# A change to a kernel

A Trainium2 kernel in raw Bass. Each change is traced through the code before it is run; then its result is given, and at the end why.

## The inputs

From the reference program:

~~~python
D_MODEL = 1024
BATCH = 1
SEQ = 512
DEPTH = 2
CHUNK = 64
Q_BLOCK = 128
EPS = 1e-6
ML_HEADS = 4
ML_HD = 256
ML_W = ML_HEADS * ML_HD
ML_CONV = 4
GLA_HEADS = 4
GLA_DK = 64
GLA_DV = 128
GLA_WK = GLA_HEADS * GLA_DK
GLA_W = GLA_HEADS * GLA_DV
GLA_RANK = 16
GLA_TAU = 16.0
DSA_HEADS = 4
DSA_HD = 128
DSA_W = DSA_HEADS * DSA_HD
IDX_HEADS = 8
IDX_DIM = 64
TOPK_MAX = 256
REL_BUCKETS = 32
REL_MAX_DIST = 128
D_MIX = ML_W + GLA_W + DSA_W
COLUMN_LAYOUT = (
    ('ml_q', ML_W), ('ml_k', ML_W), ('ml_v', ML_W), ('ml_o', ML_W), ('ml_z', ML_W),
    ('ml_i', ML_HEADS), ('ml_f', ML_HEADS),
    ('gla_q', GLA_WK), ('gla_k', GLA_WK), ('gla_v', GLA_W), ('gla_a', GLA_RANK), ('gla_r', GLA_W),
    ('dsa_q', DSA_W), ('dsa_k', DSA_W), ('dsa_v', DSA_W), ('dsa_z', DSA_W),
    ('idx_q', IDX_HEADS * IDX_DIM), ('idx_k', IDX_DIM), ('idx_w', IDX_HEADS),
)
N_IN = sum(width for _, width in COLUMN_LAYOUT)
DEPTH_2 = 1
RWKV_HEAD_DIM = 64
DECAY_LORA = 64
N_DIR = 2
def setup_inputs(seed=0):
    out = dict(first_inputs(seed))
    for name, value in second_inputs(seed + 1).items():
        if name != "x":
            out[name + "_2"] = value
    return out
def setup_inputs(seed=0):
    import zlib
    import numpy as np
    out = dict(_drawn_inputs(seed))
    spreads = {}
    factors = {'ml_conv_b': 6.492,
     'ml_b_i': 64.0,
     'ml_norm_g': 3.843,
     'gla_b_a': 8.0,
     'gla_norm_g': 6.122,
     'dsa_q_g': 8.0,
     'dsa_k_g': 8.0,
     'rel_bias': 5.349,
     'rwkv_w2_2': 22.35,
     'rwkv_a2_2': 8.0,
     'rwkv_k_k_2': 16.924,
     'rwkv_k_a_2': 3.056,
     'rwkv_ln_w_2': 15.224,
     'rwkv_ln_b_2': 64.0,
     'da_lq2_2': 3.403,
     'da_lk2_2': 6.97,
     'da_subln_w_2': 12.445,
     'norm_ple_2': 200.0,
     'da_lq1_2': 3.726,
     'da_lk1_2': 3.182,
     'norm_ffn_2': 3.507,
     'rwkv_r_k_2': 3.645}
    for name, (base, spread) in spreads.items():
        noise = np.random.default_rng([zlib.crc32(name.encode()), seed]).standard_normal(out[name].shape)
        drawn = base * np.exp(spread * noise) if base else spread * noise
        out[name] = jnp.asarray(drawn.astype(out[name].dtype))
    for name, factor in factors.items():
        out[name] = (out[name] * factor).astype(out[name].dtype)
    return out
~~~

## The kernel

This version passes the check below. Parts that the changes do not touch are left out, as marked.

~~~python
from contextlib import ExitStack, contextmanager
import math
import concourse.bass as bass
from concourse import mybir
F32 = mybir.dt.float32
F32R = mybir.dt.float32r
ALU = mybir.AluOpType
ACT = mybir.ActivationFunctionType
AX_X = mybir.AxisListType.X
P = 128
S = 512
T = S // P
# ... lines 13 to 15 left out
CHUNK = 64
PER_HEADS = 4
AHEAD_AT = 4
NCH = S // CHUNK
# ... lines 20 to 49 left out
for _n, _w in (("ident", 128), ("ones", 128), ("halves", 128), ("causal", 128), ("chunk_incl_f", 128),
# ... lines 51 to 60 left out
        self.eng, self.sem, self.n = eng, sem, 0
# ... lines 62 to 67 left out
def stage(nc, *names):
    STAGES[0] += 1
    sems = {n: nc.alloc_semaphore(name=f"{n}_{STAGES[0]}") for n in names}
# ... lines 71 to 74 left out
def by_tile(x):
# ... lines 76 to 93 left out
def turns(n):
    for _ in range(n):
        yield
# ... lines 97 to 103 left out
def product_stage(nc, m, weights, units, splits=(), all_first=False, side=None, banks=NB, norm=None, begun=None, begun_split=NSPLIT, ahead=(), late=(), held=(), stores=(), scaled=None, arrive=(), arrivals=None, constants=()):
# ... lines 105 to 113 left out
    bank, before, last_in = [], [], {}
    for u in units:
        for n, _ in enumerate(u["jobs"]):
# ... lines 117 to 131 left out
    side = side or Side([], *[(lambda eng, sem: iter(())) for _ in range(3)])
    loads = norm or ()
    with stage(nc, *side.names, *(arrivals.names if arrivals else ()), "loaded", "xn_ready", "mm_ready", "tile_free", "granule_used", "act_evac", "dve_evac", "dve_own", "high_ready", "low_ready", "x_high", "late", "stored",
# ... lines 135 to 139 left out
        def _(sp):
# ... lines 141 to 167 left out
        def _(pe):
            g = 0
            beside = side.tensor(pe, sem)
            for u, unit in enumerate(units):
                for n in range(unit["granules"]):
# ... lines 173 to 180 left out
                    if unit.get("by_tile"):
# ... lines 182 to 217 left out
            for _ in beside:
                pass
        @block.scalar
        def _(act):
# ... lines 222 to 262 left out
            for _ in beside:
                pass
        @block.gpsimd
        def _(pool):
# ... lines 267 to 276 left out
        def _(dve):
            own = Chain(dve, sem["dve_own"])
            if arrivals:
                for _ in arrivals.vector(dve, sem):
                    pass
            beside = side.vector(dve, sem)
            if scaled:
# ... lines 284 to 298 left out
                for _ in lead:
# ... lines 300 to 314 left out
            for _ in beside:
# ... lines 316 to 349 left out
def head_norms(nc, m, items, width, post, rs, eps=None):
    with stage(nc, "sq_ready", "sum_ready", "log_ready", "rstd_ready", "tile_done", "dve_own") as (block, sem):
        g = len(items[0])
        @block.scalar
        def _(act):
# ... lines 355 to 366 left out
        def _(pe):
# ... lines 368 to 373 left out
        def _(dve):
# ... lines 375 to 379 left out
def norm_side(m, name, items, width, post, squares, rs, bank, starts, ready, order):
    sq, total, log, rstd, own_n = (f"{name}_{n}" for n in ("sq", "sum", "log", "rstd", "own"))
# ... lines 382 to 452 left out
def arrival_sides(m, name, bank, gain, xn, squares):
    done, high, low, sq, added, total, log, rstd = (f"{name}_{n}" for n in ("xn", "high", "low", "sq", "added", "sum", "log", "rstd"))
# ... lines 455 to 503 left out
    nothing = lambda eng, sem: iter(())
    return Side([], nothing, lead_scalar, lead_vector), Side([done, high, low, sq, added, total, log, rstd], tensor, scalar, nothing)
def renormalise_side(m, name, gain, xn, at, inner, jobs):
    done, high, low = (f"{name}_{n}" for n in ("again", "again_high", "again_low"))
# ... lines 508 to 535 left out
def scaled_side(m, name, bank, ends, counts, gain, xn, keep=None, loads=0):
    sq, taken, pair, total, log, rstd, done, high, low = (f"{name}_{n}" for n in ("sq", "taken", "pair", "sum", "log", "rstd", "xn", "high", "low"))
# ... lines 538 to 709 left out
def mlstm_gates(m, bank, jobs_before_qk, dve_base=0):
# ... lines 711 to 757 left out
    def tensor(pe, sem):
# ... lines 759 to 761 left out
        for j in range(T):
            last = pe.matmul(m.ps[:, bank, j * ML_H:(j + 1) * ML_H], u[:, j * P:(j + 1) * P], m.ident[0:ML_H, 0:ML_H],
# ... lines 764 to 783 left out
def mlstm_side(m, after, act_jobs, dve_jobs, flips=0):
# ... lines 785 to 946 left out
def gla_side(m, banks, qkv_jobs, act_jobs):
# ... lines 948 to 954 left out
    def tensor(pe, sem):
# ... lines 956 to 961 left out
        for i in range(2):
            pe.wait_ge(sem["scaled"], 2 * i + 2)
            for t in range(T):
                ins = pe.transpose(AB[i][:, t * P:(t + 1) * P], k[:, i, t * P:(t + 1) * P], m.ident)
            ins.then_inc(sem["gla_tr_ready"], 1)
        def chunk_pair(r):
            for c in range(2 * r, min(2 * r + 2, NCH - 1)):
# ... lines 969 to 982 left out
        def read(c):
            pe.wait_ge(sem["state_ready"], c)
            for h in range(GLA_H):
                up = 64 * (h % 2)
                ins = pe.matmul(o[h][:, c * CHUNK:(c + 1) * CHUNK], state[up:up + 64, c % 4, h // 2, :],
                                q[up:up + 64, h // 2, c * CHUNK:(c + 1) * CHUNK], start=False, stop=(c == NCH - 1))
# ... lines 989 to 1007 left out
        for r in range(1, NCH // 2):
# ... lines 1009 to 1012 left out
        read(NCH - 1)
# ... lines 1014 to 1021 left out
    def vector(dve, sem):
# ... lines 1023 to 1046 left out
        for h in range(GLA_H):
            dve.wait_ge(sem["attn_ready"], h + 1)
            dve.tensor_tensor(by_tile(attn[:, h, :]), by_tile(o[h]), four(m.chunk_incl_f), ALU.mult).then_inc(sem["attn_masked"], 1)
        for r in range(NCH // 2):
            dve.wait_ge(sem["kv_ready"], min(2 * r + 2, NCH - 1))
            for c in range(2 * r, min(2 * r + 2, NCH - 1)):
# ... lines 1053 to 1073 left out
            own.wait()
            dve.tensor_tensor(m.yT[:, 8 + h, :], x, m.yT[:, 8 + h, :], ALU.mult).then_inc(sem["gla_out"], 1)
    def scalar(act, sem):
        own = Chain(act, sem["gla_act"])
        yield
        for i in range(2):
            act.wait_ge(sem["gla_abs_ready"], i + 1)
            own.op(act.activation(ek[:, i, :], ek[:, i, :], ACT.Exp, scale=-1.0))
        own.wait()
        for i in range(2):
            act.activation(ek[:, i, :], ek[:, i, :], ACT.Ln, bias=1.0).then_inc(sem["gla_log_ready"], 1)
        yield
        for i in range(2):
            act.wait_ge(sem["gla_cum_ready"], i + 1)
            act.activation(ek[:, i, :], eq[:, i, :], ACT.Exp, scale=-1.0 / 16).then_inc(sem["gla_exp_ready"], 1)
            act.wait_ge(sem["gla_exp_ready"], 2 * i + 1)
            act.activation(eq[:, i, :], eq[:, i, :], ACT.Exp, scale=1.0 / 16).then_inc(sem["gla_exp_ready"], 1)
        yield
        for i in range(2):
            act.wait_ge(sem["gla_tr_ready"], i + 1)
            act.activation(ktok[:, i, :], AB[i], ACT.Copy).then_inc(sem["copied"], 1)
        yield from turns(6)
        act.wait_ge(sem["read_done"], NCH - 1)
        for h in range(GLA_H):
            act.activation(z[:, h % 2, :] if h < 2 else ek[:, h % 2, :], o[h], ACT.Square).then_inc(sem["gla_sq"], 1)
        yield
        for h in range(GLA_H):
            if h % 2 == 0:
                yield
            act.wait_ge(sem["gla_sum"], h + 1)
            act.activation(m.gla_rs[:, h, :], AB[h % 2], ACT.Ln, bias=m.eps, scale=1.0 / 128).then_inc(sem["gla_log"], 1)
        yield
        act.wait_ge(sem["gla_log"], GLA_H)
        for h in range(GLA_H):
            act.activation(m.gla_rs[:, h, :], m.gla_rs[:, h, :], ACT.Exp, scale=-0.5).then_inc(sem["gla_rstd"], 1)
    return Side(["gla_z_ready", "gla_abs_ready", "gla_log_ready", "gla_cum_ready", "gla_exp_ready", "scaled", "gla_tr_ready", "gla_act", "gla_dve",
                 "copied", "attn_ready", "attn_masked", "kv_ready", "state_ready", "read_done", "gla_sq", "gla_sum",
                 "gla_log", "gla_rstd", "gla_out"], tensor, scalar, vector)
# ... lines 1112 to 1117 stand in the diff
    q, k = m.dsa_q, m.dsa_k
    qg, kg = m.c1("dsa_qg", 1), m.c1("dsa_kg", 1)
    def post(dve, own, i, x, rstd):
        own.op(dve.scalar_tensor_tensor(out=x, in0=x, scalar=(qg if i < DSA_H else kg), in1=rstd, op0=ALU.mult, op1=ALU.mult))
    def ready(act, sem, i):
        act.wait_ge(sem["act_evac"], q_jobs + i + 1)
    return norm_side(m, "qk", [[q[:, h, :]] for h in range(DSA_H)] + [[k[:, h, :]] for h in range(DSA_H)], 128, post,
                     m.rs, m.dsa_norm_rs, bank, [start + n for n in range(2 * DSA_H)],
                     ready, [i for h in range(DSA_H) for i in (h, DSA_H + h)])
def index_side(m, banks, turn_bank, start, base=0, constants_in=0):
    off = m.dsa_off
    steps = [(t, h) for t in range(1, T) for h in range(IDX_H)]
    R = len(banks)
    def tensor(pe, sem):
        yield from turns(2 * start + 1)
        if constants_in:
            pe.wait_ge(sem["late"], 16 * constants_in)
        pe.wait_ge(sem["act_evac"], base + 5)
        for j in range(T):
            ins = pe.matmul(m.ps[:, turn_bank, j * IDX_H:(j + 1) * IDX_H], m.gate_rows[:, j * P:(j + 1) * P],
                            m.ident[32:64, 52:52 + IDX_H], start=True, stop=True)
        ins.then_inc(sem["weights_turned"], 1)
        for n, (t, h) in enumerate(steps):
            lo = 64 * (h % 2)
            if n >= R:
                pe.wait_ge(sem["relu_ready"], n - R + 1)
            pe.matmul(m.ps[:, banks[n % R], 0:(t + 1) * P], m.idx_q[lo:lo + 64, h // 2, t * P:(t + 1) * P],
                      m.idx_k[lo:lo + 64, 0:(t + 1) * P], start=True, stop=True).then_inc(sem["idx_ready"], 1)
            if n % R == R - 1:
                yield from turns(2)
    def scalar(act, sem):
        yield from turns(start)
        for n, (t, h) in enumerate(steps):
            act.wait_ge(sem["idx_ready"], n + 1)
            if n >= 4:
                act.wait_ge(sem["taken"], n - 3)
            act.activation(m.tmp[:, n % 4, 0:(t + 1) * P], m.ps[:, banks[n % R], 0:(t + 1) * P], ACT.Relu).then_inc(sem["relu_ready"], 1)
            if n % R == R - 1:
# ... lines 1156 to 1206 left out
def dsa_side(m, banks):
# ... lines 1208 to 1212 left out
    def tensor(pe, sem):
        yield
        for g in range(N + 4):
# ... lines 1216 to 1224 left out
            if 0 <= n < N:
# ... lines 1226 to 1229 left out
                for j in range(t + 1):
                    ins = pe.transpose(tbank[:, j * P:(j + 1) * P], m.rs[:, n % 2, j * P:(j + 1) * P], m.ident)
# ... lines 1232 to 1320 left out
def rwkv_keys_side(m, banks, base=0):
# ... lines 1322 to 1326 left out
    def vector(dve, sem):
        own = Chain(dve, sem["keys_own"])
        yield from turns(3)
        for d, (sg, a, cum, ex, ex_in, ex_neg) in enumerate(temps):
# ... lines 1331 to 1335 left out
            else:
                total = chunked(cum)[:, :, CHUNK - 1:CHUNK].broadcast_to([P, NCH, CHUNK])
# ... lines 1338 to 1412 left out
    def tensor(pe, sem):
# ... lines 1414 to 1426 left out
        for t in range(T):
            pe.wait_ge(sem["clamped"], t + 1)
            for i in range(4):
                ins = pe.transpose(m.ps[:, banks[t], i * P:(i + 1) * P], v[:, i, t * P:(t + 1) * P], m.ident)
# ... lines 1431 to 1437 left out
def every(mask):
    return mask.rearrange("p (a n) -> p a n", a=1).broadcast_to([P, NCH, CHUNK])
# ... lines 1440 to 1445 left out
class Way:
    def __init__(self, m, d):
        self.d, self.bank = d, 4 * d
        mats = m.rw_mats[:, 8 * d:8 * d + 8, :]
        self.AT, self.BT, self.M, self.MT, self.MbT, self.MkT, _, self.T1 = (mats[:, n, :] for n in range(8))
# ... lines 1451 to 1458 left out
        self.bet_t, self.kha_t = by_tile(mats[:, 6, :]), by_tile(tok[:, 3, :])
# ... lines 1460 to 1474 left out
    def at(self, n):
        return n if self.d == 0 else NCH - 1 - n
# ... lines 1477 to 1496 left out
def rwkv_stage(nc, m, ahead):
    ways = [Way(m, 0), Way(m, 1)]
    ch = chunked
    PER = 4
# ... lines 1501 to 1505 left out
    with stage(nc, "dve_own", "pool_own", "lora_ready", "turn_ready", "sig_ready", "gs_ready", "s_ready", "yi_ready", "yi_taken",
# ... lines 1507 to 1509 left out
        def _(sp):
            for g, (name, value) in enumerate((("pz_ready1", PER), ("yh_ready0", PER), ("yh_ready0", PER))):
# ... lines 1512 to 1516 left out
        def _(pe):
# ... lines 1518 to 1546 left out
            def turned_inverse(w):
                for j in range(T):
                    ins = pe.transpose(bank(w, 3)[:, j * P:(j + 1) * P], w.M[:, j * P:(j + 1) * P], m.ident)
                return ins
            def transposed(w):
                for x in range(NCH):
# ... lines 1553 to 1561 left out
            def turn(i, n):
                w, x = ways[n % 2], n // 2
                for t in range(T):
                    ins = pe.transpose(m.ps[:, 2, t * P:(t + 1) * P], (w.kap_of, w.bet_of, w.kha_of)[x](i)[:, t * P:(t + 1) * P], m.ident)
# ... lines 1566 to 1575 left out
            def walk(i, n):
                if n == 1:
                    pe.wait_ge(sem["gh_taken0"], 2 * i + 2)
                    pe.wait_ge(sem["gh_taken1"], 2 * i + 2)
                else:
                    pe.wait_ge(sem["s_ready"], 12 * i + 2 * (n - 1))
                for w in ways:
                    x = g_place(w.at(n))
                    for hh in range(2):
                        lo = 256 + 128 * (n % 2) + 64 * w.d
                        ins = pe.matmul(m.ps[HALF[hh], 6, lo:lo + 64], w.g[HALF[hh], x:x + 64], w.state(m, n)[HALF[hh], :],
                                        start=True, stop=True)
                ins.then_inc(sem["gs_ready"], 1)
            def walk_out(i):
# ... lines 1590 to 1592 left out
                for n in range(1, NCH):
                    for w in ways:
                        c = w.at(n)
                        for hh in range(2):
                            ins = pe.matmul(m.ps[HALF[hh], 6, c * 64:c * 64 + 64], w.state(m, n)[HALF[hh], :],
                                            w.rho[i % 2][HALF[hh], pair_place(c):pair_place(c) + 64], start=(n == 1 and w.d == 0),
                                            stop=(n == NCH - 1 and w.d == 1))
                ins.then_inc(sem["yi_ready"], 1)
            def beside(i, slot):
                more = i + 1 < PER
# ... lines 1603 to 1622 left out
                if i and 1 <= slot <= 6:
                    walk(i - 1, slot)
# ... lines 1625 to 1643 left out
            for i in range(PER):
                more = i + 1 < PER
# ... lines 1646 to 1678 left out
                    beside(i, 2 * n - 1)
                for w in ways:
                    pe.wait_ge(sem[f"mt_ready{w.d}"], (LAST + 1) * (i + 1))
                    pe.wait_ge(sem[f"bv_copied{w.d}"], i + 1)
                    pe.wait_ge(sem[f"tok_ready{w.d}"], 3 * i + 1)
                    for j in range(T):
                        for h, p in QUADS:
                            x = 2 * j + p
                            ins = pe.matmul(m.ps[HALF[p], w.bank + h, j * P:j * P + P],
                                            w.MT[HALF[h], 64 * x:64 * x + 64], w.cat[HALF[h], x, :], start=True, stop=True)
                    ins.then_inc(sem[f"pz_ready{w.d}"], 1)
                for w in ways:
                    pe.wait_ge(sem[f"pz_copied{w.d}"], i + 1)
                    pe.wait_ge(sem[f"mb_masked{w.d}"], i + 1)
                    pe.wait_ge(sem[f"tok_ready{w.d}"], 3 * i + 2)
                    if w.d == 0:
                        pe.wait_ge(sem["tok_ready1"], 3 * i + 3)
                    elif i:
                        pe.wait_ge(sem["yi_taken"], i)
                    for t in range(T):
                        for p, hh in QUADS:
                            out = m.ps[HALF[hh], w.bank + 2 + p, :].rearrange("q (x n) -> q x n", x=2)[:, :, 64 * turn_of(t):64 * turn_of(t) + 64]
                            ins = pe.matmul(out, w.nPZ[HALF[p], at_slot(hh, t), 0:64], w.MbT_bet(p, hh, t), start=True, stop=True)
                    ins.then_inc(sem[f"rg_ready{w.d}"], 1)
                for w in ways:
                    pe.wait_ge(sem[f"mk_masked{w.d}"], i + 1)
                    pe.wait_ge(sem[f"tok_ready{w.d}"], 3 * i + 3)
                    for t in range(T):
                        values = [m.rw_vtok[HALF[p], t, i * P + 64 * hh:i * P + 64 * hh + 64] for p, hh in QUADS]
                        for (p, hh), v in zip(QUADS, values):
                            pe.matmul(m.ps[HALF[hh], w.bank + p, t * 64:t * 64 + 64], v,
                                      w.MkT[HALF[p], 256 * hh + 64 * turn_of(t):256 * hh + 64 * turn_of(t) + 64], start=True, stop=False)
                        for p, hh in QUADS:
                            pe.matmul(m.ps[HALF[hh], w.bank + p, t * 64:t * 64 + 64], w.nPZ[HALF[p], at_slot(hh, t), 64:P],
                                      w.MbT[HALF[p], 256 * hh + 64 * turn_of(t):256 * hh + 64 * turn_of(t) + 64], start=False, stop=True)
                        for (p, hh), v in zip(QUADS, values):
                            pe.matmul(m.ps[HALF[hh], w.bank + p, 256 + t * 64:320 + t * 64], w.kha_t[HALF[p], t, HALF[hh]], v,
                                      start=True, stop=False)
                        for p, hh in QUADS:
# ... lines 1718 to 1723 stand in the diff
                for w, src in zip(ways, (m.ps[:, 2, :], m.ps[:, 7, :])):
                    act.wait_ge(sem["lora_ready"], 4 * (i - 1) + 2 * x + w.d + 1)
                    act.activation((w.sg, w.a)[x], src, ACT.Sigmoid,
                                   bias=m.c2(("w0", "a0")[x], 8)[:, 4 * w.d + i:4 * w.d + i + 1]).then_inc(sem["sig_ready"], 1)
            def exponentials(i, w):
                act.wait_ge(sem[f"ex_ready{w.d}"], i)
                act.activation(w.ex_in, w.cum, ACT.Exp, scale=-RATE).then_inc(sem[f"exp_ready{w.d}"], 1)
                act.activation(w.ex_neg, w.cum, ACT.Exp, scale=RATE).then_inc(sem[f"exp_ready{w.d}"], 1)
                act.activation(w.sg, w.ex, ACT.Exp, scale=-RATE).then_inc(sem[f"exp_ready{w.d}"], 1)
            def turned(i, n):
                w, x = ways[n % 2], n // 2
                act.wait_ge(sem["turn_ready"], 6 * i + n + 1)
                src = by_tile(m.ps[:, 2, :])
                if x == 0:
                    dst = w.cat[:, :, 0:64].rearrange("p (h t) n -> p h t n", h=2)
                    src = src.rearrange("p t (h n) -> p h t n", h=2)
                else:
                    dst = (w.bet_t, w.kha_t)[x - 1]
                act.activation(dst, src, ACT.Copy).then_inc(sem[f"tok_ready{w.d}"], 1)
            def keyed_values(i, w):
                act.wait_ge(sem[f"bv_ready{w.d}"], i + 1)
                dst = w.cat[:, :, 64:P].rearrange("q (j a) n -> q a j n", a=2)
                src = m.ps[:, w.bank + 2:w.bank + 4, 0:256].rearrange("q a (j n) -> q a j n", n=CHUNK)
                act.activation(dst, src, ACT.Copy).then_inc(sem[f"bv_copied{w.d}"], 1)
            def both_halves(w, dst):
                src = m.ps[:, w.bank + 2:w.bank + 4, :].rearrange("p a (t x n) -> p x (a t) n", x=2, n=CHUNK)
                return act.activation(dst.rearrange("p x (c n) -> p x c n", n=CHUNK), src, ACT.Copy)
            def beside(i, slot):
                more = i + 1 < PER
                if slot in (0, 2, 4, 6, 8):
                    turned(i, slot // 2)
                if slot == 9:
                    turned(i, 5)
                if slot in (1, 3) and more:
                    sigmoids(i + 1, slot // 2)
                if slot in (5, 7):
                    keyed_values(i, ways[(slot - 5) // 2])
                if slot in (7, 8) and more:
                    exponentials(i + 1, ways[slot - 7])
            def ahead_high(part):
                act.wait_ge(sem["ahead0_loaded"], 16)
                act.activation(m.wh[:, AHEAD_AT % NSPLIT, part], m.raw[:, AHEAD_AT % NRAW, part], ACT.Copy).then_inc(sem["high_ready"], 1)
            for i in range(PER):
                for w in ways:
                    act.wait_ge(sem[f"at_ready{w.d}"], i + 1)
                    both_halves(w, w.AT_MbT).then_inc(sem[f"at_copied{w.d}"], 1)
                for w in ways:
                    act.wait_ge(sem[f"bt_ready{w.d}"], i + 1)
                    both_halves(w, w.BT_MkT).then_inc(sem[f"bt_copied{w.d}"], 1)
                for n in range(1, LAST + 1):
                    for w in ways:
                        act.wait_ge(sem[f"xt_ready{w.d}"], (LAST + 1) * i + n)
                        act.activation(w.MT, m.ps[:, w.bank + 3, :], ACT.Copy).then_inc(sem[f"mt_ready{w.d}"], 1)
                    beside(i, 2 * n - 2)
                    beside(i, 2 * n - 1)
                for w in ways:
                    act.wait_ge(sem[f"pz_ready{w.d}"], i + 1)
                    act.activation(w.nPZ, m.ps[:, w.bank:w.bank + 2, :].rearrange("p a (t n) -> p (a t) n", n=P), ACT.Copy,
                                   scale=-1.0).then_inc(sem[f"pz_copied{w.d}"], 1)
                for w in ways:
                    act.wait_ge(sem[f"r_taken{w.d}"], i + 1)
                    if i == 0:
                        act.wait_ge(sem["r_taken1"], 1)
                    if i + 1 < PER:
                        g = w.g.rearrange("q (p n) -> q p n", p=2)
                        act.activation(g, m.ps[:, w.bank + 2:w.bank + 4, 256:S], ACT.Copy).then_inc(sem[f"g_copied{w.d}"], 1)
                y = m.rw_y[:, i, :].rearrange("q (t p n) -> q p t n", p=2, n=64)
                if i + 1 == PER:
                    ahead_high(slice(S, GRAN))
# ... lines 1793 to 1803 stand in the diff
            own = Chain(pool, sem["pool_own"])
            def carried(i):
                eye4 = m.eye64.rearrange("q (c n) -> q c n", c=1).broadcast_to([P, NCH, 64])
                for w in ways:
                    pool.wait_ge(sem[f"g_copied{w.d}"], i + 1)
                    pool.tensor_tensor(ch(w.g), ch(w.g), eye4, ALU.add).then_inc(sem[f"gh_taken{w.d}"], 1)
                for w in ways:
                    el = m.rw_el[:, i % 2, w.d, :].rearrange("q (t p n) -> q p t n", p=2, n=1).broadcast_to([P, 2, T, 64])
                    h = w.h.rearrange("q (p t n) -> q p t n", p=2, n=64)
                    pool.wait_ge(sem[f"h_copied{w.d}"], i + 1)
                    pool.tensor_tensor(h, h, el, ALU.mult).then_inc(sem[f"gh_taken{w.d}"], 1)
            def sums(i, w):
                pool.wait_ge(sem[f"scan_ready{w.d}"], i)
                if w.d == 0:
                    pool.tensor_tensor(w.sg, w.cum, w.sg, ALU.subtract).then_inc(sem["ex_ready0"], 1)
                else:
                    total = ch(w.cum)[:, :, CHUNK - 1:CHUNK].broadcast_to([P, NCH, CHUNK])
                    own.op(pool.tensor_tensor(ch(w.ex), total, ch(w.cum), ALU.subtract))
                    own.wait()
                    pool.tensor_tensor(w.cum, w.ex, w.sg, ALU.add).then_inc(sem["ex_ready1"], 1)
            def rates(i, w):
                kd = m.rw_kds[:, i, :] if w.d == 0 else m.rw_kd1
                pool.wait_ge(sem["sig_ready"], 4 * (i - 1) + 3 + w.d)
                own.op(pool.tensor_scalar(kd, w.a, m.c2("k_a", 4)[:, i:i + 1], m.cols[:, 24 + i:25 + i], ALU.mult, ALU.add))
                own.wait()
                own.op(pool.tensor_tensor(kd, kd, m.rw_u[:, 4 + i, :], ALU.mult))
                pool.tensor_tensor(w.a, w.a, m.rw_kk[:, i, :], ALU.mult).then_inc(sem[f"rate_ready{w.d}"], 1)
            def keys(i, w):
                kd = m.rw_kds[:, i, :] if w.d == 0 else m.rw_kd1
                pool.wait_ge(sem[f"exp_ready{w.d}"], 3 * i)
                pool.wait_ge(sem[f"tok_ready{w.d}"], 3 * i)
                own.wait()
                pool.tensor_tensor(w.kha, kd, w.ex_neg, ALU.mult).then_inc(sem[f"kha_ready{w.d}"], 1)
            pool.wait_ge(sem["rest_ready"], 1)
            for i in range(PER):
                if i:
                    carried(i - 1)
                for w in ways:
                    pool.wait_ge(sem[f"bt_copied{w.d}"], i + 1)
# ... lines 1843 to 1846 left out
                if i + 1 < PER:
# ... lines 1848 to 1860 left out
        def _(dve):
# ... lines 1862 to 1875 left out
            def walk(i, n):
                dve.wait_ge(sem["gs_ready"], 6 * i + n)
                for w in ways:
                    c = w.at(n)
                    lo, x = 256 + 128 * (n % 2) + 64 * w.d, place(c)
                    dve.scalar_tensor_tensor(out=w.state(m, n + 1), in0=m.ps[:, 6, lo:lo + 64], scalar=m.rw_el[:, i % 2, w.d, c:c + 1],
                                             in1=w.h[:, x:x + 64], op0=ALU.mult, op1=ALU.add).then_inc(sem["s_ready"], 1)
# ... lines 1883 to 1887 left out
            def beside(i, slot):
                if i and 1 <= slot <= 6:
                    walk(i - 1, slot)
                if i and slot == 8:
                    walk_out(i - 1)
                if i + 1 < PER and slot in (3, 5):
# ... lines 1894 to 1917 left out
            for i in range(PER):
# ... lines 1919 to 1936 left out
                            dve.wait_ge(sem[f"xt_ready{w.d}"], (LAST + 1) * (i + 1))
                            dve.wait_ge(sem[f"mt_ready{w.d}"], (LAST + 1) * i + n)
                            dve.tensor_tensor(w.MT, w.MT, m.ps[:, w.bank + 3, :], ALU.subtract).then_inc(sem[f"mt_ready{w.d}"], 1)
                    beside(i, 2 * n - 1)
                if i + 1 < PER:
                    for w in ways:
                        keys(i + 1, w)
                for w in ways:
                    to = w.rho[i % 2] if i + 1 < PER else m.rw_last_rho[:, w.d, :]
                    rho, to = (x.rearrange("q (a p n) -> q p a n", p=2, n=P) for x in (w.rho_of(i), to))
                    more = m.ps[:, w.bank + 2:w.bank + 4, 0:256].rearrange("q p (a n) -> q p a n", n=P)
                    dve.wait_ge(sem[f"rg_ready{w.d}"], i + 1)
                    dve.tensor_tensor(to, rho, more, ALU.add).then_inc(sem[f"r_taken{w.d}"], 1)
                    if i + 1 == PER:
                        eye4 = m.eye64.rearrange("q (p t n) -> q p t n", p=1, t=1).broadcast_to([P, 2, T, 64])
                        g = w.g.rearrange("q (p t n) -> q p t n", p=2, n=64)
                        dve.tensor_tensor(g, m.ps[:, w.bank + 2:w.bank + 4, 256:S].rearrange("q p (t n) -> q p t n", n=64), eye4,
                                          ALU.add).then_inc(sem[f"gh_taken{w.d}"], 1)
                y = m.rw_y[:, i, :].rearrange("q (t p n) -> q p t n", p=2, n=64)
                dve.wait_ge(sem["y_taken0"], i + 1)
                if i + 1 == PER:
                    last_h(i, ways[0])
                dve.wait_ge(sem["yh_ready1"], i + 1)
                dve.tensor_tensor(y, y, m.ps[:, 4:6, 0:256].rearrange("q p (t n) -> q p t n", n=64), ALU.add).then_inc(sem["y_taken1"], 1)
                if i + 1 == PER:
                    last_h(i, ways[1])
def rwkv_finish_side(m, bank):
    ways = [Way(m, 0), Way(m, 1)]
    y, last = m.rw_y, PER_HEADS - 1
    work = m.rw_square
    small = m.ps[:, bank + 2, :]
    def tensor(pe, sem):
        def walk(n):
            if n > 1:
                pe.wait_ge(sem["s_ready"], 2 * (n - 1))
            for w in ways:
                x = g_place(w.at(n))
                for hh in range(2):
                    lo = 256 + 128 * (n % 2) + 64 * w.d
# ... lines 1976 to 1985 stand in the diff
        for n in range(1, NCH):
            for w in ways:
                c = w.at(n)
                for hh in range(2):
                    ins = pe.matmul(small[HALF[hh], c * 64:c * 64 + 64], w.state(m, n)[HALF[hh], :],
                                    m.rw_last_rho[HALF[hh], w.d, pair_place(c):pair_place(c) + 64], start=(n == 1 and w.d == 0),
                                    stop=(n == NCH - 1 and w.d == 1))
        ins.then_inc(sem["yi_ready"], 1)
        yield
        pe.wait_ge(sem["yi_taken"], 1)
        for i in range(4):
            pe.matmul(m.ps[:, bank + i, :], m.halves, y[:, i, :], start=True, stop=True).then_inc(sem["mean_ready"], 1)
        yield from turns(3)
        for i in range(4):
            pe.wait_ge(sem["y_sq"], i + 1)
            pe.matmul(m.ps[:, bank + i, :], m.halves, work[:, i, :], start=True, stop=True).then_inc(sem["var_ready"], 1)
        yield from turns(3)
        for i in range(4):
            pe.wait_ge(sem["rk_ready"], i + 1)
            pe.wait_ge(sem["var_log"], i + 1)
            pe.matmul(m.ps[:, bank + i, :], m.halves, work[:, i, :], start=True, stop=True).then_inc(sem["bonus_ready"], 1)
        yield from turns(2)
        pe.wait_ge(sem["gate_in"], 1)
        for i in range(4):
            pe.wait_ge(sem["bonus_taken"], i + 1)
            pe.matmul(m.ps[:, bank + i, :], m.c2("g2", 512)[:, i * P:(i + 1) * P], m.rw_u[:, 14, :], start=True,
                      stop=True).then_inc(sem["gate_ready"], 1)
    def scalar(act, sem):
        yield
        act.activation(m.rw_u[:, 14, :], m.rw_u[:, 14, :], ACT.Sigmoid).then_inc(sem["gate_in"], 1)
        yield from turns(2)
        for i in range(4):
            act.wait_ge(sem["d_ready"], i + 1)
            act.activation(work[:, i, :], y[:, i, :], ACT.Square).then_inc(sem["y_sq"], 1)
        yield
        for i in range(4):
            act.wait_ge(sem["var_ready"], i + 1)
            act.activation(m.tmp[:, i, :], m.ps[:, bank + i, :], ACT.Ln, scale=1.0 / 64, bias=m.gn_eps).then_inc(sem["var_log"], 1)
        act.wait_ge(sem["var_log"], 4)
        for i in range(4):
            act.activation(m.tmp[:, i, :], m.tmp[:, i, :], ACT.Exp, scale=-0.5).then_inc(sem["y_rstd"], 1)
        yield
    def vector(dve, sem):
# ... lines 2029 to 2038 stand in the diff
                c = w.at(n)
                lo, x = 256 + 128 * (n % 2) + 64 * w.d, place(c)
                dve.scalar_tensor_tensor(out=w.state(m, n + 1), in0=small[:, lo:lo + 64], scalar=m.rw_el[:, last % 2, w.d, c:c + 1],
                                         in1=w.h[:, x:x + 64], op0=ALU.mult, op1=ALU.add).then_inc(sem["s_ready"], 1)
        yield
        yield
        dve.wait_ge(sem["yi_ready"], 1)
        dve.tensor_tensor(y[:, last, :], y[:, last, :], small, ALU.add).then_inc(sem["yi_taken"], 1)
        for i in range(4):
            dve.wait_ge(sem["mean_ready"], i + 1)
            dve.scalar_tensor_tensor(out=y[:, i, :], in0=m.ps[:, bank + i, :], scalar=-1.0 / 64, in1=y[:, i, :],
                                     op0=ALU.mult, op1=ALU.add).then_inc(sem["d_ready"], 1)
        for i in range(4):
            dve.wait_ge(sem["var_ready"], i + 1)
            dve.scalar_tensor_tensor(out=work[:, i, :], in0=m.rw_u[:, i, :], scalar=m.c2("r_k", 4)[:, i:i + 1],
                                     in1=m.rw_kds[:, i, :], op0=ALU.mult, op1=ALU.mult).then_inc(sem["rk_ready"], 1)
        for i in range(4):
            dve.wait_ge(sem["bonus_ready"], i + 1)
            dve.tensor_tensor(m.rw_kds[:, i, :], m.ps[:, bank + i, :], m.rw_u[:, 8 + i, :], ALU.mult).then_inc(sem["bonus_taken"], 1)
        for i in range(4):
            dve.wait_ge(sem["y_rstd"], i + 1)
            own.op(dve.scalar_tensor_tensor(out=y[:, i, :], in0=y[:, i, :], scalar=m.c2("ln_w", 4)[:, i:i + 1], in1=m.tmp[:, i, :],
                                            op0=ALU.mult, op1=ALU.mult))
        dve.wait_ge(sem["bonus_taken"], 4)
        own.wait()
        for i in range(4):
            own.op(dve.scalar_tensor_tensor(out=y[:, i, :], in0=y[:, i, :], scalar=m.c2("ln_b", 4)[:, i:i + 1], in1=m.rw_kds[:, i, :],
                                            op0=ALU.add, op1=ALU.add))
        own.wait()
        for i in range(4):
            dve.wait_ge(sem["gate_ready"], i + 1)
            dve.tensor_tensor(y[:, i, :], y[:, i, :], m.ps[:, bank + i, :], ALU.mult).then_inc(sem["rw_done"], 1)
        yield
    return Side(["gs_ready", "s_ready", "yi_ready", "yi_taken", "mean_ready", "d_ready", "y_sq", "var_ready", "var_log", "y_rstd",
                 "rk_ready", "bonus_ready", "bonus_taken", "gate_in", "gate_ready", "rw_done", "finish_own"], tensor, scalar, lambda dve, sem: iter(())), vector
LAMBDA0 = 0.8 - 0.6 * math.exp(0.0)
ROPE_AT, DIFF_AT = 8, 11
def diff_side(m, banks, qk_jobs):
# ... lines 2077 to 2085 left out
    def tensor(pe, sem):
# ... lines 2087 to 2102 left out
        for g in range(END):
            n = g - 2
            if 0 <= n < N:
# ... lines 2106 to 2108 left out
                for j in range(T):
                    ins = pe.transpose(tbank[:, j * P:(j + 1) * P], m.tmp[:, n % 2, j * P:(j + 1) * P], m.ident)
# ... lines 2111 to 2133 left out
    def scalar(act, sem):
# ... lines 2135 to 2138 left out
        for g in range(END):
# ... lines 2140 to 2148 left out
            if 0 <= n < N:
# ... lines 2150 to 2153 left out
                act.activation(m.probT[:, :, t * P:(t + 1) * P], by_tile(tbank), ACT.Copy).then_inc(sem["tr_copied"], 1)
# ... lines 2155 to 2253 left out
def build(nc, w_first, w_second, small1, small2, consts, rel, xT, pT, vec_scratch, out, tap=None):
    m = Memory()
    STAGES[0] = 0
    with ExitStack() as ctx:
# ... lines 2258 to 2292 left out
        m.ps = ctx.enter_context(nc.psum_tensor("ps", [P, 8, S], F32))
        m.c1 = lambda n, w: small[:, C1[n]:C1[n] + w]
        m.c2 = lambda n, w: small[:, C2[n]:C2[n] + w]
        m.ident, m.ones, m.halves, m.causal = (base[:, n * P:(n + 1) * P] for n in range(4))
# ... lines 2297 to 2371 left out
        def first_products(layer):
            units = features(m.x, lambda i: m.idx_q[:, i, :], 4, copy_to)
            units += [unit(feature_job(m.x, 0, kt=KD, kw=P, act=gates_out), granules=1)]
            for u in units[0:2]:
                u["by_tile"] = True
# ... lines 2377 to 2392 left out
        def second_and_next(layer, begun, after, weights_after, gain, xn, loads, side_after, keep=None, ahead=()):
# ... lines 2394 to 2410 left out
            outs[0]["by_tile"] = True
            outs[0]["needs"] = lambda tile: ("y_low", 1 + max(split_at.index(k) for k in range(tile + 1)))
            outs[1]["after"] = [("gla_out", GLA_H)]
            dsa = [(at - 8 + 2 * k if k < 3 else at + 1, [("o_taken", DSA_H)] + ([("read_done", NCH - 1)] if k == 3 else []), 12 + k) for k in range(4)]
# ... lines 2415 to 2425 left out
            after[0]["by_tile"] = True
# ... lines 2427 to 2460 left out
        begun = len(weights)
        for layer in range(DEPTH - 1):
            units, weights = first_products(layer + 1)
            begun = second_and_next(layer, begun, units, weights, m.c1("norm_g", 8), m.normed, small_in[layer + 1], first_sides,
                                    ahead=second_weights(layer + 1)[:NRAW])
        def w2(first, n):
            return [w_second[i, :, g * GRAN:(g + 1) * GRAN] for i in range(first, first + n) for g in range(2)]
        rwkv_in = [(small[:, 0:8], small2[:, 0:8]), (small[:, 8:N2], small2[:, 8:N2]), (m.rw_masks[:, 0:1088], consts[:, CC["clevel_f"]:CC["clevel_f"] + 1088])]
        xn = arena[:, 20:24, :]
        projections, slots = features(m.x, lambda i: i, 15, lambda i: copy_to(m.rw_u[:, i, :]) if i in (2, 3, 14) else shifted(m, i)), (6, 2, 3, 0, 4, 5, 1, 7)
        second_and_next(DEPTH - 1, begun, [projections[n] for n in slots], [w for n in slots for w in w2(n, 1)], m.c2("norm_mix", 8), xn,
                        rwkv_in, lambda act_base, dve_base: rwkv_keys_side(m, (4, 5, 6, 7), base=dve_base), keep=m.rstd_mix)
        rwkv_stage(nc, m, w2(8, 2))
        rope_in = [(m.rope_cos, consts[:, CC["rope_cos"]:CC["rope_cos"] + S]),
                   (m.rope_sin, consts[:, CC["rope_sin"]:CC["rope_sin"] + S]),
                   (m.rope_perm, consts[:, CC["rope_perm"]:CC["rope_perm"] + P])]
        def gated(f):
            g = m.da_gates[:, f, :]
            return dict(dve=lambda e, ps, own: e.tensor_tensor(g, ps, g, ALU.mult))
        def gated_add(f):
            total, g = m.da_gates[:, f, :], m.da_gates[:, 8 + f, :]
            def go(e, ps, own):
                own.op(e.tensor_tensor(g, ps, g, ALU.mult))
                own.wait()
                own.op(e.tensor_tensor(total, total, g, ALU.add))
                own.wait()
                own.op(e.tensor_copy(m.merged.high(f), total))
                own.wait()
                return e.tensor_tensor(m.merged.low(f), total, m.merged.high(f).bitcast(F32), ALU.subtract)
            return dict(dve=go)
        cols = features(m.x, lambda i: arena[:, i, :], 8, copy_to) + tokens(m.x, m.da_v, 1)
        cols += features(m.x, lambda i: m.da_gates[:, i, :], 16, sigmoid_to)
        branches = []
        for parts, evac, name in ((m.rw_parts, gated, "rw_parts"), (m.da_parts, gated_add, "da_parts")):
            of_branch = [unit(*[feature_job(parts, P * j, **evac(f + j)) for j in range(2)], granules=1) for f in range(0, 8, 2)]
            of_branch[0]["needs"] = lambda tile, name=name: (name, tile + 1)
            branches += of_branch
        outs = features(m.merged, lambda i: m.xT[:, i, :], 8, add_to)
        outs[0]["needs"] = lambda tile: ("dve_evac", 8 + tile + 1)
        outs[0]["by_tile"] = True
        mixing = cols + branches + outs
        branches_done = sum(len(u["jobs"]) for u in cols + branches)
        start, gated_jobs = granules(mixing), count(mixing, "dve")
        outs_at = start - granules(outs)
        to_ffn = scaled_side(m, "ffn", 7, [outs_at + 2 * n + 1 for n in range(4)], [gated_jobs - KD + 2 * n + 2 for n in range(4)],
                             m.c2("norm_ffn", 8), arena[:, 38:42, :])
        rstd = m.tmp[:, 1, :]
        def relu2(f):
            h, high, low = m.hid[:, f, :], m.hidden.high(f), m.hidden.low(f)
            def square_in_parts(e, ps, own):
                own.op(e.tensor_tensor(h, h, rstd, ALU.mult))
                own.wait()
                own.op(e.tensor_tensor(high, h, h, ALU.mult))
                own.op(e.tensor_tensor(h, h, h, ALU.mult))
                own.wait()
                return e.tensor_tensor(low, h, high.bitcast(F32), ALU.subtract)
            return dict(act=lambda e, ps: e.activation(h, ps, ACT.Relu), dve=square_in_parts)
        ffn = []
        for half in range(2):
            ups = features(m.x, lambda i: i, 16, relu2)
            downs = [unit(feature_job(m.hidden, 0, kt=8, kw=P, **add_to(m.xT[:, f, :]))) for f in range(KD)]
            downs[0]["needs"] = lambda tile, first=gated_jobs + half * (16 + KD): ("dve_evac", first + tile + 1)
            ffn += ups + downs
        ffn[0]["needs"] = lambda tile: ("ffn_low", tile + 1)
        ffn[0]["by_tile"] = True
        ffn_end, ffn_jobs = start + granules(ffn), gated_jobs + count(ffn, "dve")
        downs_at = ffn_end - 2 * KD
        to_ple = scaled_side(m, "ple", 7, [downs_at + 4 * n + 3 for n in range(4)], [ffn_jobs - KD + 2 * n + 2 for n in range(4)],
                             m.c2("norm_ple", 8), arena[:, 44:48, :])
        to_pp = split_side("pp", [(downs_at + 1, [("late", 80), ("dve_evac", ffn_jobs - KD)], m.p[:, k, :], m.pp.high(k), m.pp.low(k)) for k in range(2)])
        def scaled_to(dst):
            return dict(dve=lambda e, ps, own: e.tensor_tensor(dst, ps, rstd, ALU.mult))
        projected = [unit(*[feature_job(m.pp, P * j, kt=2, kw=512, **copy_to(m.embedding[:, f + j, :])) for j in range(4)], granules=1) for f in (0, 4)]
        projected[0]["needs"] = lambda tile: ("pp_low", tile + 1)
        ple = features(m.x, lambda i: m.gates[:, i, :], 8, scaled_to)
        ple[0]["needs"] = lambda tile: ("ple_low", tile + 1)
        ple[0]["by_tile"] = True
        for u in ffn + projected + ple:
            u["banks"] = 7
        ple_at = ffn_end + granules(projected)
        dst = arena[:, 8:16, :]
        to_out = embed_side(m, 7, [ple_at + 2 * n + 1 for n in range(4)], [ffn_jobs + 2 * n + 2 for n in range(4)],
                            count(mixing + ffn + projected, "act"), m.c2("norm_final", 8), dst)
# ... lines 2544 to 2547 left out
        product_stage(nc, m, w2(8, 22) + w2(30, 8) + w2(46, 8) + w2(38, 8) + w2(54, 8) + w2(66, 1) + w2(62, 4),
                      mixing + ffn + projected + ple, banks=4, late=late, begun=AHEAD_AT, begun_split=1,
# ... lines 2550 to 2562 left out
        both = w[:, lo:lo + 512].reshape(KD, P, 512).transpose(1, 0, 2).reshape(P, 2 * SLOT)
# ... lines 2564 to 2642 left out
def constants():
# ... lines 2644 to 2649 left out
    put("ident", p == x)
# ... lines 2651 to 2697 left out
~~~

## The check

Each version is built for the chip and then run in the instruction-level simulator with its race detector on. The run must end, and the outputs must be finite and agree with the reference within bounds. A version can fail by a data race, a semaphore race, a deadlock, NaN or inf, wrong values, a read of memory that it has not written, or a refusal by the build. The simulator fills memory that was never written with NaN and refuses most reads of bytes that still belong to an earlier tile. The race detector takes semaphore waits and drains, with what follows from them, as order. Queue order serves between TensorE's matmuls and transposes, except in the row-tile case below; on another engine it does not order a compute instruction's write after an earlier compute instruction's read, whatever the distance. It also counts as data races, when nothing orders them, two engines on one PSUM bank and 32-partition quadrant, reads included; two matmuls from different row tiles of one tiling mode into one bank and quadrant; and two Pool instructions in which different Q7 cores both read or both write the same 16 partitions, the cores being counted from each operand's start partition. A wait on an engine's compute instruction covers its earlier compute instructions. Most reads of SBUF or PSUM bytes last written under another tensor's name are refused, padding included.

## Change 1, to the kernel above

~~~diff
--- before.py
+++ after.py
@@ -1112,6 +1112,7 @@
 GONE = -3.0e38
 NEVER = -2.0e38
 DSA_AT, GLA_AT = 12, 32
+BRIDGE = 8
 IDX_AT = 5
 OFF = -1.0e30
 def dsa_norms(m, bank, start, q_jobs):
@@ -1718,6 +1719,8 @@
                             ins = pe.matmul(m.ps[HALF[hh], w.bank + p, 256 + t * 64:320 + t * 64], w.bet_t[HALF[p], t, HALF[hh]],
                                             w.nPZ[HALF[p], at_slot(hh, t), 64:P], start=False, stop=True)
                     ins.then_inc(sem[f"yh_ready{w.d}"], 1)
+            for _ in range(BRIDGE):
+                pe.matmul(m.ps[:, 7, 0:P], m.ident, m.ident, start=True, stop=True)
         @block.scalar
         def _(act):
             def sigmoids(i, x):
@@ -1793,11 +1796,12 @@
                 act.wait_ge(sem["yh_ready0"], i + 1)
                 act.activation(y, m.ps[:, 0:2, 0:256].rearrange("q p (t n) -> q p t n", n=64), ACT.Copy).then_inc(sem["y_taken0"], 1)
                 for w in ways:
-                    if w.d:
+                    if w.d and i + 1 < PER:
                         act.wait_ge(sem["y_taken1"], i + 1)
                     if i + 1 < PER:
                         h = w.h.rearrange("q (p n) -> q p n", p=2)
                         act.activation(h, m.ps[:, w.bank:w.bank + 2, 256:S], ACT.Copy).then_inc(sem[f"h_copied{w.d}"], 1)
+            act.wait_ge(sem["yh_ready1"], PER)
             ahead_high(slice(0, S))
         @block.gpsimd
         def _(pool):
@@ -1976,10 +1980,11 @@
                     ins = pe.matmul(small[HALF[hh], lo:lo + 64], w.g[HALF[hh], x:x + 64], w.state(m, n)[HALF[hh], :],
                                     start=True, stop=True)
             ins.then_inc(sem["gs_ready"], 1)
-        for n in range(1, 3):
-            walk(n)
-        for n in range(3, NCH - 1):
+        walk(1)
+        for n in range(2, NCH - 1):
             yield
+            if n == 2:
+                yield
             walk(n)
         yield
         pe.wait_ge(sem["s_ready"], 2 * (NCH - 2))
@@ -2029,10 +2034,7 @@
         own = Chain(dve, sem["finish_own"])
         for n in range(1, NCH - 1):
             yield
-            if n == 3:
-                yield
-            if n == 5:
-                yield
+            if n > 1:
                 yield
             dve.wait_ge(sem["gs_ready"], n)
             for w in ways:
~~~

### Trace

1. The hunks in order.
 - `BRIDGE = 8` is a new module constant.
 - `rwkv_stage`, TensorE: after the loop over `PER`, eight matmuls `pe.matmul(m.ps[:, 7, 0:P], m.ident, m.ident, start=True, stop=True)`. They touch PSUM bank 7, columns 0 to 127, all 128 partitions, with no wait and no increment.
 - `rwkv_stage`, ScalarE: the wait on `y_taken1` is dropped for the last trip, and `act.wait_ge(sem["yh_ready1"], PER)` is put before the last `ahead_high(slice(0, S))`.
 - `rwkv_finish_side`, tensor: `walk(2)` moves behind two yields; `walk(3)` to `walk(6)` keep one yield each.
 - `rwkv_finish_side`, vector: the yields before the steps `n` change.

2. Legality and sources of the new matmuls. `m.ident` is 128 by 128 in `base`, which earlier transposes such as `turned_inverse` already read, so its bytes are written. The output is 128 fp32 columns, 512 bytes inside one 2 KiB bank. The target is PSUM. Nothing closes badly here; the open matter is who else uses bank 7 when they run.

3. Users of bank 7 in `rwkv_stage`. `Way` gives `self.bank = 4 * d`, so way 1 holds banks 4 to 7.
 - The transposed inverse goes to `bank(w, 3)`, which for way 1 is bank 7; its readers post `mt_ready1`.
 - Before the `pz` products PE waits `mt_ready1 >= (LAST + 1) * (i + 1)`, so those reads are ordered.
 - The `rg` products write `m.ps[HALF[hh], w.bank + 2 + p, :]`: with `w.bank = 4` these are banks 6 and 7, ended by `then_inc(sem["rg_ready1"], 1)`.
 - `sigmoids` reads bank 7 as its source for way 1, but only for `i + 1 < PER`, so its last read is in trip 2. Way 1's `sig_ready` leads through `rates`, `keys` and the following trip.

4. The readers of the last `rg` result, trip i = 3. `PER = 4` in the stage, so this is the last trip. VectorE runs, for way 0 then way 1:
 - `dve.wait_ge(sem["rg_ready1"], 4)`;
 - `tensor_tensor(to, rho, more, ALU.add)` with `more = m.ps[:, 6:8, 0:256]`, which posts `r_taken1`;
 - because `i + 1 == PER`, `tensor_tensor(g, m.ps[:, 6:8, 256:S], eye4, ALU.add)`, which posts `gh_taken1`.
 Both instructions read bank 7 in all four quadrants. The first reads exactly the columns 0 to 127 (within 0 to 255) that the new matmuls overwrite.

5. Does PE learn that these reads are over before the new matmuls? After posting `rg_ready1` it runs:
 - for way 0: `mk_masked0 >= 4`, `tok_ready0 >= 12`, then the value products into banks 0 and 1, `yh_ready0`;
 - for way 1: `mk_masked1 >= 4`, `tok_ready1 >= 12`, then the products into banks 4 and 5, `yh_ready1`;
 - then the eight bridge matmuls.
 No wait on `r_taken1` or `gh_taken1` appears between. `tok_ready1` is posted by ScalarE's `turned(i, 5)` at slot 9, which ScalarE issues before its own waits on `r_taken`. The VectorE lines after `r_taken1` are printed to the trip's end and post no `mk_masked`; a `mk_masked` increment earlier in VectorE's trip, or on GpSimd after `bt_copied`, says nothing of these reads. The lines that post `mk_masked` are left out, but the mask concerns data from `bt_copied`, which precedes `rg` on the path.

6. Could the length of the work between serve as order? Between `rg_ready1` and the bridge lie 64 matmuls per way, 128 in all. That is a time gap, and VectorE first runs way 0's two adds, then way 1's. Distance in time is not a semaphore edge. Row tiles apart, TensorE queue order covers TensorE writes against each other, not VectorE's reads. The Trainium skill's PSUM page states that two engines on one bank and quadrant must be separated by a semaphore, whatever the columns, and that a collision is an error, not a stall. So the second read, in columns 256 to 511 of bank 7, also conflicts although its bytes are disjoint.

7. Does the dropped ScalarE wait matter to the finding? In the last trip ScalarE used to wait on `y_taken1 >= 4`, which VectorE posts after the way-1 reads. That wait sat on ScalarE and never ordered PE. The new `yh_ready1 >= 4` covers every PE instruction up to the last value product. The dropped wait also covered VectorE's work up to the `y` add; whether `ahead_high` overwrites something VectorE still reads depends on where `m.wh` lies, on lines left out. The semaphore itself is posted by PE alone, once a trip, so 4 is unambiguous.

8. The finish side, tensor. After the change: `walk(1)`, two yields, `walk(2)`, then one yield before each of `walk(3)` to `walk(6)`: 6 yields, and one more before the `yi` products. Before it was 4 and one more. `walk(n)` still waits `s_ready >= 2 * (n - 1)`: 2 for n = 2, 10 for n = 6. All six walks are still emitted, each posting `gs_ready` once.

9. The finish side, vector. Yields before step n were 2, 2, 3, 2, 3, 2, in all 14; now 1, 2, 2, 2, 2, 2, in all 11. VectorE reaches each step earlier in its turns while PE's walks from n = 2 on come two yields later. VectorE's `gs_ready >= n` could block it before a job PE needs evacuated, but how turns map to granules and jobs is in lines left out, so a cycle cannot be shown. The column reuse among walks, within the one bank `bank + 2`, alternates by `n % 2`, and `walk(n)` waits on `s_ready` of step n - 1, which covers the reads of steps n - 1 and n - 2. The data flow is intact.

10. Weighing. The retiming in the finish side shows no fault in the printed lines. The bridge is different: PE writes bank 7 with `start=True` while VectorE's `more` and `g` reads of the same bank and quadrants in trip 3 are joined to it only by `rg_ready1`, which runs from PE to VectorE. No return edge exists before the stage closes. The missing order holds on every schedule; if the timing were bad the values in `m.rw_last_rho` would also be wrong, but the detector meets the unordered pair first. The forecast is a data race on PSUM bank 7.

Verdict before the run: it fails with a data race (chance of passing: 7 in 100).

### Result

The version failed with a data race.

~~~text
PsumBankConflict: PSUM bank conflict (core 0): PE WRITE(ps) and the earlier DVE READ(ps) both use PSUM bank 7, partitions 0-31, and nothing orders them: the earlier instruction is DVE instruction #1323 and engine PE is only synchronized with DVE instructions through #1319.
Prior Instruction I-16221 : DVE TensorTensor out=[dt.float32@arena_set+17920:[[25600, 128], [1, 512]]] in=[dt.float32@ps_set+3328:[[4096, 128], [512, 2], [1, 256]], dt.float32@arena_set+7168:[[25600, 128], [0, 2], [0, 4], [1, 64]]] op=AluOpType.add  update:S[gh_taken1_4]++1
Current Instruction I-15390 :  PE Matmult out=[dt.float32@ps_set+3584:[[4096, 128], [1, 128]]] in=[dt.float32@base_set:[[1664, 128], [1, 128]], dt.float32@base_set:[[1664, 128], [1, 128]]] start_tensor_calc=True stop_tensor_calc=True tile_size=(128, 128) tile_position=(0, 0) 
~~~

## Trying a fix

Steps 4, 5 and 10 found this fault: the PE write into bank 7 is a bridge matmul, and DVE #1323 is the last trip's `g` add, posting `gh_taken1`, while PE knows DVE only through #1319. A repair can make PE wait for that add.

~~~diff
--- before.py
+++ after.py
@@ -1720,4 +1720,5 @@
                                             w.nPZ[HALF[p], at_slot(hh, t), 64:P], start=False, stop=True)
                     ins.then_inc(sem[f"yh_ready{w.d}"], 1)
+            pe.wait_ge(sem["gh_taken1"], 2 * PER - 1)
             for _ in range(BRIDGE):
                 pe.matmul(m.ps[:, 7, 0:P], m.ident, m.ident, start=True, stop=True)
~~~

`carried` posts `gh_taken1` twice for each of trips 0 to 2, and `walk(2, 1)` waits for 6 before the last `rg_ready1`, so 7 names the `g` add, which covers the earlier `more` read. `last_h` likely posts the eighth, later on VectorE, which is safe. No cycle arises: the add needs only work already issued. The overlap of `m.wh`, freed by the dropped `y_taken1` wait, and the new finish-side turns rest on left-out lines and remain the risk. Chance of passing: 82 in 100.

The patched version deadlocked.

~~~text
DeadlockException: Deadlock detected!
simulate(): machine quiescent with 63 timeline(s) still parked — deadlock:
  core 0 I-16270: parked on SemWait { wait: SyncWait { sync_type: semaphore, id: 175, ant_name: Some("low_ready_5"), wait_mode: sem_ge_imm, wait_value: Some(4), wait_reg: None }, receive_overhead_ns: 0 }
  core 0 I-16542: parked on DeviceAcquire { device: Engine { engine: PE, component: WAIT_STAGE }, role: OTHER, parts: DeviceParts { mask: 65535, mode: 0 } }
  core 0 I-16542: parked on SemWait { wait: SyncWait { sync_type: semaphore, id: 179, ant_name: Some("x_low_5"), wait_mode: sem_ge_imm, wait_value: Some(4), wait_reg: None }, receive_overhead_ns: 29 }
  core 0 I-16543: parked on DeviceAcquire { device: Engine { engine: PE, component: WAIT_STAGE }, role: OTHER, parts: DeviceParts { mask: 65535, mode: 0 } }
[cut]
~~~

### A second try, on top of the first

The bank 7 fault is gone; a deadlock that it hid shows in stage 5. The printed list is cut. I-16542, likely PE in its first granule, waits for `x_low_5` 4, while `low_ready_5` is likely SP's wait. VectorE likely splits one tile per turn of `vector`, so three are done when its step 2, after 1 + 2 yields, waits for `gs_ready` 2. The hunk that moved `walk(2)` behind two yields puts that increment after the granules PE cannot finish. A repair can hold the VectorE steps back. The version that passed reached PE turns 2, 3 and 4 with VectorE at yields 9, 12 and 14, and later turns at 16. Placing steps 2 to 5 there keeps the walks and the bridge as changed.

~~~diff
--- before.py
+++ after.py
@@ -2036,6 +2036,5 @@
         for n in range(1, NCH - 1):
             yield
-            if n > 1:
-                yield
+            yield from turns((0, 7, 2, 1, 1, 0)[n - 1])
             dve.wait_ge(sem["gs_ready"], n)
             for w in ways:
~~~

Steps 1 to 6 now come after 1, 9, 12, 14, 16 and 17 yields and meet walks at PE turns 0 and 2 to 6, pairings that the passing version's waits allowed. PE's returning waits on `s_ready` also fit it up to turn 6. The closing sums follow at 19 yields instead of 16, and PE's means two turns later; ScalarE's unchanged turns or a consumer of `rw_done` on left-out lines could still block. Chance of passing: 66 in 100.

The patched version passed the check.

The run confirms both repairs (no chip run). They cure; the bridge loses its overlap with VectorE's add, the closing sums wait 19 yields. False: "9, 12 and 14, and later turns at 16"; true are 5, 8, 9 and 11. "instead of 16" is 11. "fit it up to turn 6" fails: turn 3 needed yield 5, now 9. The tile-per-turn model guesses at left-out lines. Step 2 after five yields had a passing counterpart.

## Why change 1 failed

The rule that decides the race, from the Trainium skill's PSUM page, is bank and quadrant: disjoint bytes do not help. Before the change PE wrote nothing to bank 7 after the last trip's `rg` products in this stage, so VectorE's two reads needed no edge back to PE.

The second fault is a cycle. A side's wait stops the engine's own stage work that stands behind it, so it may ask only for what PE can reach without that work. Before, `walk(2)` stood ahead of every yield, and the first VectorE step that needed PE's second yield was step 4, after five yields. The change moved `walk(2)` to PE's second yield, but its step to VectorE's third. That the work behind it is the tiles' low parts is likely, on left-out lines.

A chip would be at risk from the race: the Trainium skill says simultaneous access raises an error and corrupts readers. Whether the two overlap in time was not run.

The trace in hindsight. The forecast of the race was right. Steps 4 to 6 decided it; step 6 named the reported read, columns 256 to 511. Step 9 is false: "2, 2, 3, 2, 3, 2, in all 14". In the old code the final yield stands under `if n == 5`, so the counts are 1, 1, 2, 1, 3, 1, in all 9. Hence "VectorE reaches each step earlier" is false too: the new total of 11 makes it later from n = 2. The second try took over the same wrong counts; its placements lie late enough all the same. Step 5 rested partly on left-out `mk_masked` lines; the message settles that no edge reached the read. Step 9's deadlock doubt was justified: with the race mended the version deadlocked, and moving only VectorE's finish steps later let the patched version pass. Step 10 said only that the printed lines showed no fault in the retiming; that did not clear it, because the work behind the waits is on left-out lines.

To carry over. When filler matmuls are added at a stage's end, find every other engine's last access to the target PSUM bank in the quadrants written, in any columns, and check that TensorE is ordered after it, by a wait on a semaphore posted by that access or by something ordered after it; elapsed matmuls give no order. When interleaved work is retimed, recount both engines' yields and check that each wait asks only for what the other engine can reach without the work behind that wait.
